# A change to a kernel

A Trainium2 kernel in Tile for eight cores. Each change is traced through the code before it is run; then its result is given, and at the end why.

## The inputs

From the reference program:

~~~python
D_MODEL = 1024
BATCH = 1
SEQ = 2048
DEPTH = 1
CHUNK = 64
Q_BLOCK = 128
EPS = 1e-6
D_MIX = D_MODEL
M_HEADS = 4
M_WIDTH = D_MIX // 2
M_HEAD_DIM = M_WIDTH // M_HEADS
CONV_WIDTH = 4
A_HEADS = 4
A_WIDTH = D_MIX - M_WIDTH
A_HEAD_DIM = A_WIDTH // A_HEADS
A_QK_DIM = A_HEAD_DIM // 2
IN_SIZES = (2 * M_WIDTH, M_WIDTH, M_WIDTH, M_HEADS, M_HEADS, A_WIDTH, A_WIDTH, A_WIDTH)
IN_COLS = sum(IN_SIZES)
IN_SPLITS = tuple(int(s) for s in np.cumsum(IN_SIZES)[:-1])
N_GROUPS = 4
EXPERTS_PER_GROUP = 8
N_EXPERTS = N_GROUPS * EXPERTS_PER_GROUP
TOP_K = 2
D_EXPERT = D_MODEL // 2
MOE_BLOCK = 256
kernel_name = 'hymba_mlstm_diffattn_hmoe_block'
_drawn_inputs = setup_float32
def setup_float32(seed: int = 0) -> dict:
    key = jax.random.key(0)
    ks = jax.random.split(key, 24)
    nrm = jax.random.normal
    f32 = jnp.float32
    L = DEPTH
    gain = lambda k, n: 1.0 + 0.01 * nrm(k, (L, n), f32)
    return {
        'x': nrm(ks[0], (BATCH, SEQ, D_MODEL), f32),
        'norm1_w': gain(ks[1], D_MODEL),
        'w_in': nrm(ks[2], (L, D_MODEL, IN_COLS), f32) * D_MODEL ** -0.5,
        'b_igate': 0.1 * nrm(ks[3], (L, M_HEADS), f32),
        'b_fgate': jnp.linspace(3.0, 6.0, M_HEADS, dtype=f32)[None, :] + 0.1 * nrm(ks[4], (L, M_HEADS), f32),
        'conv_w': nrm(ks[5], (L, CONV_WIDTH, 2 * M_WIDTH), f32) * CONV_WIDTH ** -0.5,
        'conv_b': 0.01 * nrm(ks[6], (L, 2 * M_WIDTH), f32),
        'm_norm_w': gain(ks[7], M_HEAD_DIM),
        'q_norm_w': gain(ks[8], A_QK_DIM),
        'k_norm_w': gain(ks[9], A_QK_DIM),
        'lambda_q1': 0.1 * nrm(ks[10], (L, A_QK_DIM), f32),
        'lambda_k1': 0.1 * nrm(ks[11], (L, A_QK_DIM), f32),
        'lambda_q2': 0.1 * nrm(ks[12], (L, A_QK_DIM), f32),
        'lambda_k2': 0.1 * nrm(ks[13], (L, A_QK_DIM), f32),
        'a_norm_w': gain(ks[14], A_HEAD_DIM),
        'w_out': nrm(ks[15], (L, D_MIX, D_MODEL), f32) * D_MIX ** -0.5,
        'norm2_w': gain(ks[16], D_MODEL),
        'w_group': nrm(ks[17], (L, D_MODEL, N_GROUPS), f32) * D_MODEL ** -0.5,
        'b_group': 0.01 * nrm(ks[18], (L, N_GROUPS), f32),
        'w_expert': nrm(ks[19], (L, D_MODEL, N_EXPERTS), f32) * D_MODEL ** -0.5,
        'b_expert': 0.01 * nrm(ks[20], (L, N_EXPERTS), f32),
        'w_gate': nrm(ks[21], (L, N_EXPERTS, D_MODEL, D_EXPERT), f32) * D_MODEL ** -0.5,
        'w_up': nrm(ks[22], (L, N_EXPERTS, D_MODEL, D_EXPERT), f32) * D_MODEL ** -0.5,
        'w_down': nrm(ks[23], (L, N_EXPERTS, D_EXPERT, D_MODEL), f32) * D_EXPERT ** -0.5,
    }
def setup_float32(seed=0):
    import zlib
    import numpy as np
    out = dict(_drawn_inputs(seed))
    spreads = {}
    factors = {'b_igate': 64.0,
     'conv_b': 4.506,
     'm_norm_w': 3.869,
     'q_norm_w': 5.106,
     'k_norm_w': 4.231,
     'lambda_q1': 5.857,
     'a_norm_w': 4.498,
     'norm2_w': 3.208,
     'b_group': 5.835,
     'b_expert': 4.807}
    for name, (base, spread) in spreads.items():
        noise = np.random.default_rng([zlib.crc32(name.encode()), seed]).standard_normal(out[name].shape)
        drawn = base * np.exp(spread * noise) if base else spread * noise
        out[name] = __import__('jax').numpy.asarray(drawn.astype(out[name].dtype))
    for name, factor in factors.items():
        out[name] = (out[name] * factor).astype(out[name].dtype)
    return out
def setup_inputs():
    return {k: jnp.asarray(v).astype(jnp.bfloat16) for k, v in setup_float32(0).items()}
~~~

## The kernel

This version passes the check below. Parts that the changes do not touch are left out, as marked.

~~~python
import math
from contextlib import ExitStack
import concourse.bass as bass
from concourse import mybir
A = mybir.AluOpType
AF = mybir.ActivationFunctionType
AX = mybir.AxisListType
F32 = mybir.dt.float32
BF = mybir.dt.bfloat16
F16 = mybir.dt.float16
I32 = mybir.dt.int32
U32 = mybir.dt.uint32
# ... lines 13 to 15 left out
CAP = 128
# ... lines 17 to 19 left out
def kernel(tc, ins, outs):
    nc = tc.nc
    V, S, G, T = nc.vector, nc.scalar, nc.gpsimd, nc.tensor
# ... lines 23 to 26 left out
    def dump(name, ap, shape, dt=F32):
        if DBG:
            d = nc.dram_tensor("dbg_" + name, list(shape), dt, kind="Internal")
            dma(out=d[tuple(slice(None) for _ in shape)], in_=ap)
    xall = [nc.dram_tensor(f"xall{a}", [1024, 1024], BF, kind="Internal") for a in range(2)]
    pc = [nc.dram_tensor(f"pc{a}", [1024, 1024], BF, kind="Internal") for a in range(2)]
    es = ExitStack()
    with es:
# ... lines 35 to 37 left out
        def pst(tag, shape, dt=F32):
            return ps.tile(shape, dt, name="ps_" + tag, tag=tag)
        identf = per.tile([128, 128], F32, name="identf")
        G.memset(identf[:], 0.0)
        G.affine_select(out=identf[:], in_=identf[:], compare_op=A.not_equal, fill=1.0, base=0, pattern=[[-1, 128]], channel_multiplier=1)
        identb = per.tile([128, 128], BF, name="identb")
# ... lines 44 to 51 left out
        G.affine_select(out=us[:], in_=onesf[:], compare_op=A.is_gt, fill=0.0, base=0, pattern=[[1, 128]], channel_multiplier=-1)
        cmask = per.tile([128, 4, 128], BF, name="cmask")
        G.memset(cmask[:], 0.0)
        G.affine_select(out=cmask[:], in_=cmask[:], compare_op=A.is_ge, fill=NEG, base=0, pattern=[[0, 4], [1, 128]], channel_multiplier=-1)
# ... lines 56 to 62 left out
        G.iota(iota8[:], pattern=[[1, 8]], base=0, channel_multiplier=0, allow_small_or_imprecise_dtypes=True)
# ... lines 64 to 66 left out
        V.tensor_copy(pidf[:], iota8[:, bass.ds(pid, 1)])
        i88 = per.tile([128, 4], F32, name="i88")
        V.tensor_scalar(out=i88[:], in0=iota8[:, 0:4], scalar1=8.0, scalar2=None, op0=A.mult)
        pg4 = per.tile([128, 4], F32, name="pg4")
        V.tensor_scalar(out=pg4[:], in0=i88[:], scalar1=pidf[:], scalar2=None, op0=A.add)
        usm1 = per.tile([128, 128], F16, name="usm1")
        V.tensor_scalar(out=usm1[:], in0=us[:], scalar1=-1.0, scalar2=None, op0=A.add)
        def rsqrt_into(outt, x, scale, eps, n):
            t = sm.tile([128, 16], F32, name="rst", tag="rst")
            V.tensor_scalar(out=t[:, 0:n], in0=x, scalar1=scale, scalar2=eps, op0=A.mult, op1=A.add)
            G.tensor_tensor(out=outt, in0=t[:, 0:n], in1=mhalf[:, 0:n], op=A.pow)
        def run(*gens):
            for g in gens:
                for _ in g:
                    pass
        def step(g, n=1):
            for _ in range(n):
                next(g, None)
        ENG = {mybir.EngineType.PE, mybir.EngineType.DVE, mybir.EngineType.Activation, mybir.EngineType.Pool}
# ... lines 86 to 94 left out
        def load_x(i):
            t = pb2.tile([128, 1024], BF, name="xin", tag="xin", bufs=6)
            dma(out=t[:], in_=x[i * 128:(i + 1) * 128, :])
            xts.append(t)
        load_x(0)
        vr = per.tile([28, 128], BF, name="vr")
        dma(out=vr[0:8, :], in_=ins["norm1_w"][0].rearrange("(k p) -> k p", p=128))
        wv = ins["w_in"][0].rearrange("(k p) n -> p k n", p=128)
        wA = pP.tile([128, 8, 386], BF, name="wA")
        wG = pP.tile([128, 8, 8], BF, name="wG")
        wB = pP.tile([128, 8, 256], BF, name="wB")
        dma(out=wA[:, :, 0:64], in_=wv[:, :, bass.ds(pid * 64 + 2056, 64)])
        dma(out=wA[:, :, 64:128], in_=wv[:, :, bass.ds(pid * 64 + 2568, 64)])
        dma(out=wG[:], in_=wv[:, :, 2048:2056])
        dma(out=wA[:, :, 130:258], in_=wv[:, :, bass.ds(head * 128 + 3080, 128)])
        dma(out=wA[:, :, 258:322], in_=wv[:, :, bass.ds(pid * 64 + 1024, 64)])
        dma(out=wA[:, :, 322:386], in_=wv[:, :, bass.ds(pid * 64 + 1536, 64)])
        for i in range(1, 4):
            load_x(i)
        dma(out=wB[:, :, 0:128], in_=wv[:, :, bass.ds(head * 128, 128)])
        dma(out=wB[:, :, 128:256], in_=wv[:, :, bass.ds(head * 128 + 512, 128)])
        bqk = pP.tile([128, 2, 64], BF, name="bqk")
        dma(out=bqk[:, 0, :], in_=ins["q_norm_w"][0].partition_broadcast(128))
        dma(out=bqk[:, 1, :], in_=ins["k_norm_w"][0].partition_broadcast(128))
        dma(out=vr[16:20, :], in_=ins["conv_w"][0][:, bass.ds(head * 128, 128)])
        dma(out=vr[20:24, :], in_=ins["conv_w"][0][:, bass.ds(head * 128 + 512, 128)])
        dma(out=vr[24:25, :], in_=ins["conv_b"][:, bass.ds(head * 128, 128)])
        dma(out=vr[25:26, :], in_=ins["conv_b"][:, bass.ds(head * 128 + 512, 128)])
# ... lines 123 to 127 left out
        bgt = per.tile([128, 2, 4], BF, name="bgt")
        dma(out=bgt[:, 0, :], in_=ins["b_igate"][0].partition_broadcast(128))
        dma(out=bgt[:, 1, :], in_=ins["b_fgate"][0].partition_broadcast(128))
        lamv = pP.tile([128, 4, 64], BF, name="lamv")
        for k, nme in enumerate(["lambda_q1", "lambda_k1", "lambda_q2", "lambda_k2"]):
            dma(out=lamv[:, k, :], in_=ins[nme][0].partition_broadcast(128))
        brb = per.tile([128, 36], BF, name="brb")
        dma(out=brb[:, 0:4], in_=ins["b_group"][0].partition_broadcast(128))
        dma(out=brb[:, 4:36], in_=ins["b_expert"][0].partition_broadcast(128))
        w2b = per.tile([128, 1024], BF, name="w2b")
        dma(out=w2b[:], in_=ins["norm2_w"][0].partition_broadcast(128))
        wrb = per.tile([128, 8, 36], BF, name="wrb")
        dma(out=wrb[:, :, 0:4], in_=ins["w_group"][0].rearrange("(k p) n -> p k n", p=128))
        dma(out=wrb[:, :, 4:36], in_=ins["w_expert"][0].rearrange("(k p) n -> p k n", p=128))
        xo = per.tile([128, 2, 1024], BF, name="xo")
        for a in range(2):
            dma(out=xo[:, a, :], in_=x[bass.ds(pid * 128 + a * 1024, 128), :])
        eg, eu, ed = {}, {}, {}
        def load_expert(pool, g, which="gu", gate=False):
            for nme, key, dct in (("g", "w_gate", eg), ("u", "w_up", eu)):
                if nme in which:
                    t = pool.tile([128, 8, 512], BF, name=f"e{nme}{g}")
                    if gate:
                        G.tensor_copy(t[0:1, 0, 0:1], rcv[1][0:1, 0, 0:1])
                    dma(out=t[:], in_=ins[key][0][bass.ds(pid + 8 * g, 1)].rearrange("e (k p) f -> p (e k) f", p=128))
                    dct[g] = t
        def load_down(pool, g):
            td = pool.tile([128, 4, 1024], BF, name=f"ed{g}")
            dma(out=td[:], in_=ins["w_down"][0][bass.ds(pid + 8 * g, 1)].rearrange("e (k p) f -> p (e k) f", p=128))
            ed[g] = td
        x1 = [per.tile([128, 1024], F32, name=f"x1{a}") for a in range(2)]
        zt = x1[0][:, 0:512].bitcast(BF)
        V.memset(x1[0][:, 0:512], 0.0)
        vc = per.tile([128, 28], F32, name="vc")
        pv = pst("tp", [128, 28], BF)
# ... lines 163 to 165 left out
        V.tensor_scalar(out=w1s[:], in0=vc[:, 0:8], scalar1=32.0, scalar2=None, op0=A.mult)
# ... lines 167 to 176 left out
        def small_vectors():
            pv = pst("tp", [128, 28], BF)
# ... lines 179 to 185 left out
            V.tensor_reduce(out=lsum[:], in_=lp[:], axis=AX.X, op=A.add)
            S.activation(out=lexp[:], in_=lsum[:], func=AF.Exp)
            V.scalar_tensor_tensor(out=neglam[:], in0=lexp[:, 1:2], scalar=-(0.8 - 0.6), in1=lexp[:, 0:1], op0=A.add, op1=A.subtract)
            V.tensor_copy(gb[:].unsqueeze(2), bgt[:, :, bass.ds(head, 1)])
            V.tensor_copy(brt[:], brb[:])
            for kt in range(8):
                G.tensor_scalar(out=wr[:, kt, :], in0=wrb[:, kt, :], scalar1=vc[:, 8 + kt:9 + kt], scalar2=None, op0=A.mult)
        oh8 = pP.tile([8, 4, 128], F16, name="oh8")
        oh8s = pP.tile([8, 4], F32, name="oh8s")
        V.tensor_reduce(out=oh8s[:], in_=identf[0:8, 0:8].rearrange("p (j h) -> p j h", h=2), axis=AX.X, op=A.add)
# ... lines 196 to 207 left out
        def stage_x(g):
            xTg = pb2.tile([128, 8, 512], BF, name="xT", tag="xT")
            xT.append(xTg)
            for j in range(4):
                i = 4 * g + j
                pt = pst("tp", [128, 8, 128], BF)
# ... lines 214 to 216 left out
                junk = pb2.tile([128, 1024], BF, name="junk", tag="junk")
# ... lines 218 to 221 left out
            G.tensor_tensor(out=rs[:, 4 * g:4 * g + 4], in0=t4[:], in1=mhalf[:, 0:4], op=A.pow)
            rhl = pb2.tile([128, 4, 2], F16, name="rhl", tag="rhl")
            V.tensor_copy(rhl[:, :, 0], rs[:, 4 * g:4 * g + 4])
            V.tensor_tensor(out=rhl[:, :, 1], in0=rs[:, 4 * g:4 * g + 4], in1=rhl[:, :, 0], op=A.subtract)
# ... lines 226 to 244 left out
        def stage_qk(g):
# ... lines 246 to 250 left out
            V.tensor_reduce(out=s8[:], in_=sq[:].rearrange("p j c f -> p (j c) f"), axis=AX.X, op=A.add)
# ... lines 252 to 255 left out
            G.tensor_tensor(out=rn[:], in0=s8[:], in1=mhalf[:, 0:8], op=A.pow)
# ... lines 257 to 260 left out
            G.tensor_tensor(out=qw[:], in0=qn[:, :, 0, :], in1=wqk[:].unsqueeze(1).to_broadcast([128, 4, 64]), op=A.mult)
# ... lines 262 to 265 left out
            SD.append(SDg)
            S.activation(out=SB[:], in_=qn[:, :, 1, :].unsqueeze(2).to_broadcast([128, 4, 2, 64]), func=AF.Copy, scale=8.0)
            S.activation(out=SA[:, :, 0, :], in_=qw[:], func=AF.Copy, scale=8.0)
            G.memset(SC[:, :, 64:65], 1.0)
            V.scalar_tensor_tensor(out=SC[:, :, 0:64], in0=qn[:, :, 1, :], scalar=8.0, in1=SB[:, :, 0, :], op0=A.mult, op1=A.subtract)
            V.scalar_tensor_tensor(out=SA[:, :, 1, :], in0=qw[:], scalar=8.0, in1=SA[:, :, 0, :], op0=A.mult, op1=A.subtract)
            G.tensor_copy(SDg[:, :, 0:64], SA[:, :, 0, :])
            QKg = pB.tile([128, 2, 512], F16, name=f"QK{g}")
            KBg = pB.tile([65, 512], F16, name=f"KB{g}")
            QK.append(QKg); KB.append(KBg)
# ... lines 276 to 313 left out
        def attn_max(g, tag="mm"):
            nmx = pB.tile([128, 4, 4], F32, name="nmx", tag="nmx", bufs=2)
            for j in range(4):
                nch = g + 1
                for c in range(nch):
# ... lines 319 to 323 left out
                    V.tensor_reduce(out=nmx[:, j, c:c + 1], in_=pS[:, 0:w], axis=AX.X, op=A.max, negate=True)
            V.tensor_reduce(out=SD[g][:, :, 64:65], in_=nmx[:, :, 0:g + 1], axis=AX.X, op=A.min)
# ... lines 326 to 332 left out
        def attn(g, lo=0, hi=99):
            QBg = QBs[g]
            if lo == 0:
                pos_[g] = [pst("o", [128, 2, 129]) for _ in range(2)]
# ... lines 337 to 370 left out
        V.tensor_copy(wA[:, :, 128:129], wG[:, :, bass.ds(head, 1)])
        V.tensor_copy(wA[:, :, 129:130], wG[:, :, bass.ds(head + 4, 1)])
        for kt in range(8):
            V.tensor_scalar(out=whi[:, kt, :], in0=wA[:, kt, :], scalar1=w1s[:, kt:kt + 1], scalar2=None, op0=A.mult)
            V.scalar_tensor_tensor(out=wlo[:, kt, :], in0=wA[:, kt, 0:130], scalar=w1s[:, kt:kt + 1], in1=whi[:, kt, 0:130], op0=A.mult, op1=A.subtract)
        for kt in range(8):
            G.tensor_scalar(out=wB16[:, kt, :], in0=wB[:, kt, :], scalar1=w1s[:, kt:kt + 1], scalar2=None, op0=A.mult)
        G.memset(vx[:, :, 128:129], 1.0)
        G.memset(mm[:, :, 0, 64:65], 1.0)
        for s_ in range(2):
            G.memset(pre[s_][:, 0:3], 0.0)
# ... lines 382 to 400 left out
        V.scalar_tensor_tensor(out=fab[:], in0=gif[:, 1, :], scalar=-1.0, in1=gif[:, 1, :], op0=A.mult, op1=A.min)
# ... lines 402 to 405 left out
        V.scalar_tensor_tensor(out=gif[:, 1, :], in0=gif[:, 1, :], scalar=0.0, in1=fl[:], op0=A.min, op1=A.subtract)
# ... lines 407 to 413 left out
        V.tensor_tensor_scan(out=bi[:], data0=gr[:, 1, :], data1=zer16[0:16, :], initial=0.0, op0=A.add, op1=A.add)
# ... lines 415 to 418 left out
        V.tensor_scalar(out=R3[:, 2, :], in0=bi[:], scalar1=off[:], scalar2=None, op0=A.add)
        V.tensor_tensor(out=R3[:, 0, :], in0=gr[:, 0, :], in1=R3[:, 2, :], op=A.subtract)
        cm = pB.tile([16, 128], F32, name="cm")
        V.tensor_tensor_scan(out=cm[:], data0=R3[:, 0, :], data1=R3[:, 0, :], initial=0.0, op0=A.max, op1=A.max)
# ... lines 423 to 428 left out
        V.tensor_tensor_scan(out=mrw[:, 1:17], data0=trow[:], data1=trow[:], initial=0.0, op0=A.max, op1=A.max)
# ... lines 430 to 433 left out
        V.tensor_scalar(out=R3[:, 1, :], in0=cm[:], scalar1=mpc[:], scalar2=None, op0=A.max)
        nml = pB.tile([16, 2, 128], F16, name="nml")
        V.tensor_scalar(out=nml[:, 0, :], in0=R3[:, 1, :], scalar1=-1.0, scalar2=None, op0=A.mult)
        V.scalar_tensor_tensor(out=nml[:, 1, :], in0=R3[:, 1, :], scalar=-1.0, in1=nml[:, 0, :], op0=A.mult, op1=A.subtract)
# ... lines 438 to 448 left out
        V.tensor_scalar(out=ab[:], in0=tok[:, 0, :], scalar1=LSC, scalar2=None, op0=A.add)
        ge = pB.tile([128, 4, 16], F32, name="ge")
        V.tensor_tensor(out=ge[:, 0, :], in0=tok[:, 0, :], in1=mbc[:, 1:17], op=A.subtract)
        V.scalar_tensor_tensor(out=ge[:, 1, :], in0=mbc[:, 0:16], scalar=LSC, in1=tok[:, 1, :], op0=A.add, op1=A.subtract)
        V.tensor_tensor(out=ge[:, 2, :], in0=mbc[:, 0:16], in1=mbc[:, 1:17], op=A.subtract)
        V.scalar_tensor_tensor(out=ge[:, 3, :], in0=tok[:, 2, :], scalar=-1.0, in1=tok[:, 1, :], op0=A.mult, op1=A.subtract)
        V.tensor_scalar(out=ge[:, 3, :], in0=ge[:, 3, :], scalar1=85.0, scalar2=None, op0=A.min)
# ... lines 456 to 472 left out
        pM = es.enter_context(tc.sbuf_pool(name="pM", bufs=1))
        pd2 = es.enter_context(tc.sbuf_pool(name="pd2", bufs=2))
        esC = ExitStack()
        pC = esC.enter_context(tc.sbuf_pool(name="pC", bufs=2))
        wo = pC.tile([128, 8, 1024], BF, name="wo", bufs=1)
# ... lines 478 to 480 left out
        def mlstm(g):
# ... lines 482 to 492 left out
            for j in range(4):
# ... lines 494 to 501 left out
                Chs.append((Ch, C))
# ... lines 503 to 546 left out
        h2 = [per.tile([128, 1024], BF, name=f"h2{a}") for a in range(2)]
# ... lines 548 to 558 left out
        def c1(a):
            rv = rcv[a][:].rearrange("p (h c) f -> p h c f", c=2)
            of = pC.tile([128, 4, 128], F32, name="of", tag="of", bufs=1)
# ... lines 562 to 566 left out
            for k in range(2):
                V.tensor_reduce(out=s8[:, 4 * k:4 * k + 4], in_=sqa[:, k].rearrange("p (h f) -> p h f", h=4), axis=AX.X, op=A.add)
            rn = pC.tile([128, 8], F32, name="rnc", tag="rn")
            rsqrt_into(rn[:], s8[:], 1.0 / 128, EPS, 8)
            yield
# ... lines 572 to 577 left out
        def c23(a):
# ... lines 579 to 585 left out
            yield
# ... lines 587 to 595 left out
            for n in range(2):
                px = pst("mm", [128, 512])
                for kt in range(8):
                    T.matmul(px[:], lhsT=hT[:, kt, :], rhs=wo[:, kt, n * 512:(n + 1) * 512], start=(kt == 0), stop=(kt == 7))
                ns = slice(n * 512, (n + 1) * 512)
                V.tensor_tensor(out=x1[a][:, ns], in0=px[:], in1=xo[:, a, ns], op=A.add)
                S.activation(out=junk[:, ns], in_=x1[a][:, ns], func=AF.Square, accum_out=s2[:, n:n + 1])
                if n == 0:
                    yield
            x1t(0)
            yield
            x1t(1)
            s2s = pC.tile([128, 1], F32, name="s2s", tag="s2s")
            V.tensor_tensor(out=s2s[:], in0=s2[:, 0:1], in1=s2[:, 1:2], op=A.add)
            r2 = pC.tile([128, 1], F32, name="r2", tag="r2")
            rsqrt_into(r2[:], s2s[:], 1.0 / 1024, EPS, 1)
            for n in range(2):
                ns = slice(n * 512, (n + 1) * 512)
                V.scalar_tensor_tensor(out=h2[a][:, ns], in0=x1[a][:, ns], scalar=r2[:], in1=w2b[:, ns], op0=A.mult, op1=A.mult)
                if n == 0:
                    exchange_h2(a, 0)
            yield
            pl = pst("mm", [128, 36])
            for kt in range(8):
                T.matmul(pl[:], lhsT=x1T[:, kt, :], rhs=wr[:, kt, :], start=(kt == 0), stop=(kt == 7))
            V.scalar_tensor_tensor(out=gp[:, 0:4], in0=pl[:, 0:4], scalar=r2[:], in1=brt[:, 0:4], op0=A.mult, op1=A.add)
            lg = pC.tile([128, 32], F32, name="lg", tag="lg")
            V.scalar_tensor_tensor(out=lg[:], in0=pl[:, 4:36], scalar=r2[:], in1=brt[:, 4:36], op0=A.mult, op1=A.add)
            m8 = pC.tile([128, 8], F32, name="m8", tag="m8")
            V.max(out=m8[:], in_=gp[:])
            i8 = pC.tile([128, 8], U32, name="i8", tag="i8")
            V.max_index(out=i8[:], in_max=m8[:], in_values=gp[:])
            nm = pC.tile([128, 1], F32, name="nm", tag="nm")
            V.tensor_scalar(out=nm[:], in0=m8[:, 0:1], scalar1=-1.0, scalar2=None, op0=A.mult)
            ee = pC.tile([128, 4], F32, name="ee", tag="ee")
            sg = pC.tile([128, 1], F32, name="sg", tag="sg")
            S.activation(out=ee[:], in_=gp[:, 0:4], func=AF.Exp, bias=nm[:], accum_out=sg[:])
            g8 = pC.tile([128, 1], F32, name="g8", tag="g8")
            V.tensor_scalar(out=g8[:], in0=i8[:, 0:1], scalar1=8.0, scalar2=None, op0=A.mult)
            ohg = pC.tile([128, 4], F32, name="ohg", tag="ohg")
            V.tensor_scalar(out=ohg[:], in0=i88[:], scalar1=g8[:], scalar2=None, op0=A.is_equal)
            el = pC.tile([128, 4, 8], F32, name="el", tag="el")
            V.tensor_tensor(out=el[:], in0=lg[:].rearrange("p (g e) -> p g e", g=4), in1=ohg[:].unsqueeze(2).to_broadcast([128, 4, 8]), op=A.mult)
            e8 = pC.tile([128, 8], F32, name="e8", tag="e8")
            V.tensor_reduce(out=e8[:], in_=el[:].rearrange("p g e -> p e g"), axis=AX.X, op=A.add)
            t8 = pC.tile([128, 8], F32, name="t8", tag="t8")
            V.max(out=t8[:], in_=e8[:])
            dd = pC.tile([128, 1], F32, name="dd", tag="dd")
            V.tensor_tensor(out=dd[:], in0=t8[:, 1:2], in1=t8[:, 0:1], op=A.subtract)
            S.activation(out=dd[:], in_=dd[:], func=AF.Exp)
            j8 = pC.tile([128, 8], U32, name="j8", tag="j8")
            V.max_index(out=j8[:], in_max=t8[:], in_values=e8[:])
            V.tensor_scalar(out=rt[a][:, 0:2], in0=j8[:, 0:2], scalar1=g8[:], scalar2=None, op0=A.add)
            dv = pC.tile([128, 1], F32, name="dv", tag="dv")
            V.scalar_tensor_tensor(out=dv[:], in0=dd[:], scalar=1.0, in1=sg[:], op0=A.add, op1=A.mult)
            V.reciprocal(rt[a][:, 2:3], dv[:])
            V.tensor_tensor(out=rt[a][:, 3:4], in0=rt[a][:, 2:3], in1=dd[:], op=A.mult)
            exchange_rt(a)
            exchange_h2(a, 1)
        def exchange_h2(a, n):
            ns = slice(n * 512, (n + 1) * 512)
            xo_v = xall[a][:, ns].rearrange("(r p) d -> p r d", r=8)
            with tc.collective(replica_groups=GROUPS, shared_outs=[xall[a][:, ns]], sems=1) as cc:
                inc = cc.remote_dma_broadcast_einops(xo_v, h2[a][:, ns], remote_sem=cc.sems[0], repeat="R p d -> S p R d")
                cc.wait_inc(cc.sems[0], inc, acquire=[xall[a][:, ns]])
        def exchange_rt(a):
            with tc.collective(replica_groups=GROUPS, shared_outs=[rall[:, a]], sems=1, stream="rt") as cc:
                inc = cc.remote_dma_broadcast_einops(rall[:, a], rt[a][:], remote_sem=cc.sems[0], repeat="R p e -> S p R e")
                cc.wait_inc(cc.sems[0], inc, acquire=[rall[:, a]])
        iot = pM.tile([128, 4 * CAP], F16, name="iot")
        G.iota(iot[:], pattern=[[301, 4], [1, CAP]], base=1, channel_multiplier=0, allow_small_or_imprecise_dtypes=True)
        goff = pM.tile([128, 4], F32, name="goff")
        G.iota(goff[:], pattern=[[301, 4]], base=1, channel_multiplier=0, allow_small_or_imprecise_dtypes=True)
        rstm = pM.tile([128, 4, 8], F32, name="rstm")
        V.memset(rstm[:], 1.0)
        V.memset(rstm[:, :, 0:1], 0.0)
        val = pM.tile([128, 2, 8, 4], F16, name="val")
        G.iota(val[:, :, :, 0], pattern=[[0, 2], [128, 8]], base=0, channel_multiplier=1, allow_small_or_imprecise_dtypes=True)
        G.memset(val[:, :, :, 3:4], 1.0)
        io7 = pM.tile([128, 4, 7], F32, name="io7")
        G.iota(io7[:], pattern=[[0, 4], [128, 7]], base=128, channel_multiplier=0, allow_small_or_imprecise_dtypes=True)
        def slot_index(a, psl, nb, pool, sfx=""):
# ... lines 678 to 695 stand in the diff
            eq = mt("eq", [128, 2, 4, 8])
            V.tensor_tensor(out=eq[:], in0=ra[:, :, 0:2].rearrange("p t k -> p k t").unsqueeze(2).to_broadcast([128, 2, 4, 8]),
                            in1=pg4[:].unsqueeze(1).unsqueeze(3).to_broadcast([128, 2, 4, 8]), op=A.is_equal)
            mk = mt("mk", [128, 4, 8], F16)
            V.tensor_tensor(out=mk[:], in0=eq[:, 0], in1=eq[:, 1], op=A.add)
            incl = mt("incl", [128, 4, 8], F16)
            mkf = mk[:].rearrange("p g t -> p (g t)")
            V.tensor_tensor_scan(out=incl[:].rearrange("p g t -> p (g t)"), data0=rstm[:].rearrange("p g t -> p (g t)"), data1=mkf, initial=0.0, op0=A.mult, op1=A.add)
            pcu = pst(tag, [128, 4, 9])
            T.matmul(pcu[:, :, 0:8], lhsT=onesh[:], rhs=incl[:], start=True, stop=False, skip_group_check=True)
            T.matmul(pcu[:, :, 0:8], lhsT=usm1[:], rhs=mk[:], start=False, stop=True, skip_group_check=True)
            T.matmul(pcu[:, :, 8:9], lhsT=onesh[:], rhs=incl[:, :, 7:8], start=False, stop=True, skip_group_check=True)
            eqw = mt("eqw", [128, 2, 4, 8])
            V.tensor_tensor(out=eqw[:], in0=ra[:, :, 2:4].rearrange("p t k -> p k t").unsqueeze(2).to_broadcast([128, 2, 4, 8]), in1=eq[:], op=A.mult)
            ws = mt("ws", [128, 8])
            V.tensor_reduce(out=ws[:], in_=eqw[:].rearrange("p k g t -> p t (k g)"), axis=AX.X, op=A.add)
            V.tensor_scalar(out=va[:, :, 1], in0=ws[:], scalar1=0.5, scalar2=None, op0=A.mult)
            V.scalar_tensor_tensor(out=va[:, :, 2], in0=ws[:], scalar=0.5, in1=va[:, :, 1], op0=A.mult, op1=A.subtract)
            yield
            key = mt("key", [128, 4, 8])
            V.scalar_tensor_tensor(out=key[:], in0=pcu[:, :, 0:8], scalar=300.0, in1=goff[:].unsqueeze(2).to_broadcast([128, 4, 8]), op0=A.min, op1=A.add)
            V.tensor_tensor(out=key[:], in0=key[:], in1=mk[:], op=A.mult)
            sl = mt("sl", [128, 8])
            V.tensor_reduce(out=sl[:], in_=key[:].rearrange("p g t -> p t g"), axis=AX.X, op=A.add)
            psl = pst(tag, [128, 4, 4])
            for t in range(8):
                oh = pd2.tile([128, 4 * CAP], F16, name="oh", tag="oh", bufs=2)
                V.tensor_scalar(out=oh[:], in0=iot[:], scalar1=sl[:, t:t + 1], scalar2=None, op0=A.is_equal)
                for sb in range(4):
                    T.matmul(psl[:, sb, :], lhsT=oh[:, sb * 128:(sb + 1) * 128], rhs=va[:, t, :], start=(t == 0 and sb == 0), stop=(t == 7), skip_group_check=True)
# ... lines 726 to 768 stand in the diff
            pu_ = pst("s", [128, 4, CAP])
            for f in range(4):
                for kt in range(8):
                    T.matmul(pg_[:, f, :], lhsT=wg[:, kt, f * 128:(f + 1) * 128], rhs=xgT[:, kt, :], start=(kt == 0), stop=(kt == 7))
                for kt in range(8):
                    T.matmul(pu_[:, f, :], lhsT=wu[:, kt, f * 128:(f + 1) * 128], rhs=xgT[:, kt, :], start=(kt == 0), stop=(kt == 7))
                yield
                if f % 2 == 1:
                    fs = slice(f - 1, f + 1)
                    sl_ = pd2.tile([128, 2, CAP], F32, name="sl_", tag="sl_")
                    S.activation(out=sl_[:], in_=pg_[:, fs, :], func=AF.Tanh, scale=0.5)
                    V.scalar_tensor_tensor(out=sl_[:], in0=sl_[:], scalar=1.0, in1=pg_[:, fs, :], op0=A.add, op1=A.mult)
                    V.tensor_tensor(out=hid[:, fs, :], in0=pu_[:, fs, :], in1=sl_[:], op=A.mult)
                    yield
        def down(key, a, wd, sidx, wsl):
            hid = hids[key]
            y = pd2.tile([128, 1024], BF, name="yo", tag="yo")
            for n in range(2):
                py = pst("o", [128, 512])
                for f in range(4):
                    T.matmul(py[:], lhsT=hid[:, f, :], rhs=wd[:, f, n * 512:(n + 1) * 512], start=(f == 0), stop=(f == 3))
                if n == 0:
                    S.activation(out=y[:, 0:512], in_=py[:], func=AF.Copy, scale=wsl)
                    yield
                else:
                    V.tensor_scalar(out=y[:, 512:1024], in0=py[:], scalar1=wsl, scalar2=None, op0=A.mult)
# ... lines 795 to 806 stand in the diff
                oh = pd2.tile([128, 4 * CAP], F16, name="oh", tag="oh", bufs=2)
                V.tensor_scalar(out=oh[:, 0:128], in0=iot[:, 0:128], scalar1=sls[:, t:t + 1], scalar2=None, op0=A.is_equal)
                T.matmul(psl[:, 0, :], lhsT=oh[:, 0:128], rhs=val[:, a, t, :], start=(t == 0), stop=(t == 7))
# ... lines 810 to 829 stand in the diff
            V.tensor_scalar(out=gs[:, 1:2], in0=cb[:, 4:5], scalar1=1.0, scalar2=5.0, op0=A.is_gt, op1=A.mult)
            V.scalar_tensor_tensor(out=gs[:, 0:1], in0=gf[:], scalar=1.0, in1=gs[:, 0:1], op0=A.add, op1=A.mult)
# ... lines 832 to 862 stand in the diff
            with tc.collective(replica_groups=GROUPS, shared_outs=[rp[0][:], rp[1][:]], sems=2) as cc:
                incs = [cc.remote_dma_broadcast_einops(rp[n][:], src[:, :, n * 512:(n + 1) * 512], remote_sem=cc.sems[n], rearrange="R p S d -> S p R d") for n in range(2)]
                for n in range(2):
                    cc.wait_inc(cc.sems[n], incs[n], acquire=[rp[n][:]])
            return rp
        def ret_sum(a, rp):
            fo = [pR.tile([128, 512], BF, name=f"fo{a}{n}", tag=f"fo{n}") for n in range(2)]
            for n in range(2):
                pf = pst("o", [128, 512])
                for r in range(8):
                    T.matmul(pf[:], lhsT=identb[:], rhs=rp[n][:, r, :], start=(r == 0), stop=(r == 7))
                V.tensor_tensor(out=fo[n][:], in0=pf[:], in1=x1[a][:, n * 512:(n + 1) * 512], op=A.add)
            return fo
        def ret_out(a, rp):
            ev = [pR.tile([128, 8, 512], BF, name=f"ev{a}{n}", tag=f"ev{n}") for n in range(2)]
            fo = ret_sum(a, rp)
            with tc.collective(replica_groups=GROUPS, shared_outs=[ev[0][:], ev[1][:]], sems=2, stream="ret") as cc:
                incs = [cc.remote_dma_broadcast_einops(ev[n][:], fo[n][:], remote_sem=cc.sems[n], repeat="R p d -> S p R d") for n in range(2)]
                for n in range(2):
                    cc.wait_inc(cc.sems[n], incs[n], acquire=[ev[n][:]])
            for n in range(2):
                dma(out=out[0, a * 1024:(a + 1) * 1024, n * 512:(n + 1) * 512].rearrange("(r p) d -> p r d", r=8), in_=ev[n][:])
        exchange_in(0)
        attn_max(2)
        run(c1(0))
        attn(2, 0, 6)
        run(c23(0))
        attn(2, 6)
# ... lines 891 to 896 stand in the diff
        exchange_in(1)
        esB.close()
        pD = es.enter_context(tc.sbuf_pool(name="pD", bufs=1, side="right", reuse_waits="tile"))
        with tc.manual_schedule(engines=ENG):
            load_expert(pD, 2, "u", gate=True)
# ... lines 902 to 912 stand in the diff
            step(u[1], 3)
            run(k1)
            step(u[1], 3)
# ... lines 916 to 963 stand in the diff
~~~

## The check

Each version is built for the chip and then run in the instruction-level simulator with its race detector on. The run must end, and the outputs must be finite and agree with the reference within bounds. A version can fail by a data race, a semaphore race, a deadlock, NaN or inf, wrong values, a read of memory that it has not written, or a refusal by the build. The simulator fills memory that was never written with NaN and refuses most reads of bytes that still belong to an earlier tile. Tile gives a tile its slot at its first write; tiles of one tag take their slots in the order in which the code first writes them, while other ready work may be reordered; a deadlock over slots is found when the kernel is built.

## Change 1, to the kernel above

~~~diff
--- before.py
+++ after.py
@@ -678,18 +678,20 @@
             idx = pool.tile([128, nb], I32, name=f"idx{a}_{nb}{sfx}", tag=f"idx{a}_{nb}{sfx}", bufs=1)
             V.tensor_copy(idx[:], psl[:, :, 0])
             return idx
-        def finish_slots(a, psl, nb, pool, sfx=""):
-            sv = pool.tile([128, nb, 4], F32, name=f"sv{a}_{nb}{sfx}", tag=f"sv{a}_{nb}{sfx}", bufs=1)
+        def finish_slots(psl, nb, pool, sidx, wsl, sfx=""):
+            sv = pool.tile([128, nb, 4], F32, name=f"sv{nb}{sfx}", tag=f"sv{nb}{sfx}", bufs=1)
             V.tensor_copy(sv[:], psl[:])
-            sif = pool.tile([128, nb], F32, name=f"sif{a}_{nb}{sfx}", tag=f"sif{a}_{nb}{sfx}", bufs=1)
+            sif = pool.tile([128, nb], F32, name=f"sif{nb}{sfx}", tag=f"sif{nb}{sfx}", bufs=1)
             V.tensor_scalar(out=sif[:], in0=sv[:, :, 3], scalar1=-4096.0, scalar2=4096.0, op0=A.mult, op1=A.add)
-            sidx = pool.tile([128, nb], I32, name=f"sidx{a}_{nb}{sfx}", tag=f"sidx{a}_{nb}{sfx}", bufs=1)
             V.tensor_tensor(out=sidx[:], in0=sif[:], in1=sv[:, :, 0], op=A.add)
-            wsl = pool.tile([128, nb], F32, name=f"wsl{a}_{nb}{sfx}", tag=f"wsl{a}_{nb}{sfx}", bufs=1)
             V.tensor_tensor(out=wsl[:], in0=sv[:, :, 1], in1=sv[:, :, 2], op=A.add)
-            return sidx, wsl
         disp = {}
+        def dispatch_tiles(a):
+            mt = lambda name, shape, dt=F32: pM.tile(shape, dt, name=f"{name}{a}")
+            disp[a] = dict(xg=[pd2.tile([128, 1024], BF, name="xg", tag="xg", bufs=4) for _ in range(4)], sidx=mt("sidx", [128, 4], I32),
+                           wsl=mt("wsl", [128, 4]), cb=mt("cb", [128, 5]), nxi=mt("nxi", [128, 1], I32), osl=mt("osl", [128, 8]))
         def dispatch(a, tag):
+            o = disp[a]
             mt = lambda name, shape, dt=F32: pM.tile(shape, dt, name=name, tag=name, bufs=1)
             ra = rall[:, a]
             va = val[:, a]
@@ -726,43 +728,40 @@
                 if t == 3:
                     yield
             idx = slot_index(a, psl, 4, pM)
-            xg = []
             for g in range(4):
-                t = pd2.tile([128, 1024], BF, name="xg", tag="xg", bufs=4)
-                G.indirect_dma_start(out=t[:], out_offset=None, in_=xall[a][:, :], in_offset=bass.IndirectOffsetOnAxis(ap=idx[:, g:g + 1], axis=0))
-                xg.append(t)
-            disp[a] = (None, xg)
+                G.indirect_dma_start(out=o["xg"][g][:], out_offset=None, in_=xall[a][:, :], in_offset=bass.IndirectOffsetOnAxis(ap=idx[:, g:g + 1], axis=0))
             yield
-            slots = finish_slots(a, psl, 4, pM)
+            finish_slots(psl, 4, pM, o["sidx"], o["wsl"])
             pos = mt("pos", [128, 4, 9])
             V.tensor_copy(pos[:], pcu[:])
-            ex = mt(f"ex{a}", [128, 4, 7])
+            ex = mt("ex", [128, 4, 7])
             V.tensor_tensor(out=ex[:], in0=pos[:, :, 8:9].to_broadcast([128, 4, 7]), in1=io7[:], op=A.is_gt)
-            nbx = mt(f"nbx{a}", [128, 4])
+            nbx = mt("nbx", [128, 4])
             V.tensor_reduce(out=nbx[:], in_=ex[:], axis=AX.X, op=A.add)
-            cb = mt(f"cb{a}", [128, 5])
+            cb = o["cb"]
             V.memset(cb[:, 0:1], 0.0)
             V.tensor_tensor_scan(out=cb[:, 1:5], data0=nbx[:], data1=zer16[:, 0:4], initial=0.0, op0=A.add, op1=A.add)
-            nxi = mt(f"nxi{a}", [128, 1], I32)
+            nxi = o["nxi"]
             V.tensor_copy(nxi[:], cb[:, 4:5])
-            ox = mt(f"ox{a}", [128, 4, 8])
+            ox = mt("ox", [128, 4, 8])
             V.scalar_tensor_tensor(out=ox[:], in0=pos[:, :, 0:8], scalar=float(CAP), in1=mk[:], op0=A.is_ge, op1=A.mult)
-            cbs = mt(f"cbs{a}", [128, 4])
+            cbs = mt("cbs", [128, 4])
             V.tensor_scalar(out=cbs[:], in0=cb[:, 0:4], scalar1=128.0, scalar2=-127.0, op0=A.mult, op1=A.add)
-            ov = mt(f"ov{a}", [128, 4, 8])
+            ov = mt("ov", [128, 4, 8])
             V.tensor_tensor(out=ov[:], in0=pos[:, :, 0:8], in1=cbs[:].unsqueeze(2).to_broadcast([128, 4, 8]), op=A.add)
             V.tensor_tensor(out=ov[:], in0=ov[:], in1=ox[:], op=A.mult)
-            osl = mt(f"osl{a}", [128, 8])
+            osl = o["osl"]
             V.tensor_reduce(out=osl[:], in_=ov[:].rearrange("p g t -> p t g"), axis=AX.X, op=A.add)
-            disp[a] = (slots, xg, nxi, cb, osl)
         hids = {}
-        def up(key, xg, wg, wu):
-            xgT = pd2.tile([128, 8, CAP], BF, name="xgT", tag="xgT")
+        def turn(xg, tag="xgT", bufs=2):
+            xgT = pd2.tile([128, 8, CAP], BF, name=tag, tag=tag, bufs=bufs)
             pt = pst("tp", [128, 8, 128], BF)
             for kt in range(8):
                 T.transpose(pt[:, kt, :], xg[:, kt * 128:(kt + 1) * 128], identb[:])
             V.tensor_copy(xgT[:], pt[:])
-            yield
+            return xgT
+        def up(key, xgT, g):
+            wg, wu = eg[g], eu[g]
             hid = pd2.tile([128, 4, CAP], BF, name="hid", tag="hid")
             hids[key] = hid
             pg_ = pst("mm", [128, 4, CAP])
@@ -795,12 +794,10 @@
             G.indirect_dma_start(out=pc[a][:, :], out_offset=bass.IndirectOffsetOnAxis(ap=sidx, axis=0), in_=y[:], in_offset=None, bounds_check=1023, oob_is_err=False)
             yield
         def ffn_block(a, xg, g, sidx, wsl):
-            run(up("x", xg, eg[g], eu[g]), down("x", a, ed[g], sidx, wsl))
-        def ffn_up(a, g):
-            yield from up((a, g), disp[a][1][g], eg[g], eu[g])
+            run(up("x", turn(xg, "xgTx", 1), g), down("x", a, ed[g], sidx, wsl))
         def ffn_down(a, g):
-            sidx, wsl = disp[a][0]
-            yield from down((a, g), a, ed[g], sidx[:, g:g + 1], wsl[:, g:g + 1])
+            o = disp[a]
+            yield from down((a, g), a, ed[g], o["sidx"][:, g:g + 1], o["wsl"][:, g:g + 1])
         def overflow_slots(a, sls, sfx=""):
             psl = pst("mm", [128, 1, 4])
             for t in range(8):
@@ -810,20 +807,22 @@
             idx = slot_index(a, psl, 1, pM, sfx)
             xg = pd2.tile([128, 1024], BF, name="xg5" + sfx, tag="yo" if sfx else "xg5", bufs=2 if sfx else 1)
             G.indirect_dma_start(out=xg[:], out_offset=None, in_=xall[a][:, :], in_offset=bass.IndirectOffsetOnAxis(ap=idx[:, 0:1], axis=0))
-            slots = finish_slots(a, psl, 1, pM, sfx)
-            return slots, xg
+            sidx = pM.tile([128, 1], I32, name=f"osidx{a}{sfx}", tag=f"osidx{a}{sfx}", bufs=1)
+            wsl = pM.tile([128, 1], F32, name=f"owsl{a}{sfx}", tag=f"owsl{a}{sfx}", bufs=1)
+            finish_slots(psl, 1, pM, sidx, wsl, sfx)
+            return (sidx, wsl), xg
         def block_group(a, ctr):
             gq = pM.tile([128, 4], F32, name="gq", tag="gq", bufs=1)
             if ctr is None:
-                V.tensor_scalar(out=gq[:], in0=disp[a][3][:, 1:5], scalar1=0.0, scalar2=None, op0=A.is_le)
+                V.tensor_scalar(out=gq[:], in0=disp[a]["cb"][:, 1:5], scalar1=0.0, scalar2=None, op0=A.is_le)
             else:
-                V.tensor_scalar(out=gq[:], in0=disp[a][3][:, 1:5], scalar1=128.0, scalar2=ctr, op0=A.mult, op1=A.is_le)
+                V.tensor_scalar(out=gq[:], in0=disp[a]["cb"][:, 1:5], scalar1=128.0, scalar2=ctr, op0=A.mult, op1=A.is_le)
             gf = pM.tile([128, 1], F32, name="gf", tag="gf", bufs=1)
             V.tensor_reduce(out=gf[:], in_=gq[:], axis=AX.X, op=A.add)
             return gf
         def overflow_prep(a):
-            _, _, nxi, cb, osl = disp[a]
-            slots, xg = overflow_slots(a, osl)
+            cb = disp[a]["cb"]
+            slots, xg = overflow_slots(a, disp[a]["osl"])
             gf = block_group(a, None)
             gs = pM.tile([128, 2], F32, name="gs", tag="gs", bufs=1)
             V.tensor_scalar(out=gs[:, 0:1], in0=cb[:, 4:5], scalar1=1.0, scalar2=None, op0=A.is_equal)
@@ -832,31 +831,34 @@
             si = pM.tile([128, 1], I32, name=f"si{a}")
             V.tensor_tensor(out=si[:], in0=gs[:, 0:1], in1=gs[:, 1:2], op=A.add)
             return slots, xg, si
-        def overflow(a, prep):
-            _, _, nxi, cb, osl = disp[a]
-            (sidx, wsl), xg, si = prep
-            sel = nc.values_load(si[0:1, 0:1], min_val=0, max_val=5)
-            for arm in tc.Switch(sel, 6):
-                if arm == 0:
-                    continue
-                if arm < 5:
-                    g = arm - 1
-                    ffn_block(a, xg, g, sidx[:, 0:1], wsl[:, 0:1])
-                    continue
-                n = nc.values_load(nxi[0:1, 0:1], min_val=0, max_val=8)
-                ctr = pM.tile([128, 1], F32, name=f"ctr{a}")
-                V.memset(ctr[:], 0.0)
-                with tc.For_i(0, n, 1):
-                    sls = pM.tile([128, 8], F32, name="sls", tag="sls", bufs=1)
-                    V.tensor_scalar(out=sls[:], in0=osl[:], scalar1=ctr[:], scalar2=None, op0=A.subtract)
-                    gf = block_group(a, ctr[:])
-                    gi = pM.tile([128, 1], I32, name="gi", tag="gi", bufs=1)
-                    V.tensor_copy(gi[:], gf[:])
-                    (sidx2, wsl2), xg2 = overflow_slots(a, sls, "L")
-                    gv = nc.values_load(gi[0:1, 0:1], min_val=0, max_val=3)
-                    for g in tc.Switch(gv, 4):
-                        ffn_block(a, xg2, g, sidx2[:, 0:1], wsl2[:, 0:1])
-                    V.tensor_scalar(out=ctr[:], in0=ctr[:], scalar1=128.0, scalar2=None, op0=A.add)
+        def more_blocks(a):
+            o = disp[a]
+            n = nc.values_load(o["nxi"][0:1, 0:1], min_val=0, max_val=8)
+            ctr = pM.tile([128, 1], F32, name=f"ctr{a}")
+            V.memset(ctr[:], 0.0)
+            with tc.For_i(0, n, 1):
+                sls = pM.tile([128, 8], F32, name="sls", tag="sls", bufs=1)
+                V.tensor_scalar(out=sls[:], in0=o["osl"][:], scalar1=ctr[:], scalar2=None, op0=A.subtract)
+                gf = block_group(a, ctr[:])
+                gi = pM.tile([128, 1], I32, name="gi", tag="gi", bufs=1)
+                V.tensor_copy(gi[:], gf[:])
+                (sidx2, wsl2), xg2 = overflow_slots(a, sls, "L")
+                gv = nc.values_load(gi[0:1, 0:1], min_val=0, max_val=3)
+                for g in tc.Switch(gv, 4):
+                    ffn_block(a, xg2, g, sidx2[:, 0:1], wsl2[:, 0:1])
+                V.tensor_scalar(out=ctr[:], in0=ctr[:], scalar1=128.0, scalar2=None, op0=A.add)
+        def select(prep):
+            return nc.values_load(prep[2][0:1, 0:1], min_val=0, max_val=5)
+        def switch(a, prep, sel, work):
+            (sidx, wsl), xg5, _ = prep
+            for arm in tc.Switch(sel, 6, hint=f"ov{a}"):
+                with tc.manual_schedule(engines=ENG):
+                    if 1 <= arm <= 4:
+                        work(lambda: up("x", turn(xg5, "xgTx", 1), arm - 1), down("x", a, ed[arm - 1], sidx[:, 0:1], wsl[:, 0:1]))
+                    else:
+                        work(None, None)
+                if arm == 5:
+                    more_blocks(a)
         def ret_in(a):
             rp = [pR.tile([128, 8, 512], BF, name=f"rp{a}{n}", tag=f"rp{n}") for n in range(2)]
             src = pc[a][:, :].rearrange("(s p) d -> p s d", s=8)
@@ -891,6 +893,7 @@
         attn_max(3)
         mlstm(2)
         mlstm(3)
+        dispatch_tiles(0)
         run(dispatch(0, "mm"))
         prep0 = overflow_prep(0)
         attn(3)
@@ -902,11 +905,12 @@
             load_down(pD, 2)
             load_expert(pD, 3)
             load_down(pD, 3)
-            u = [ffn_up(0, g) for g in range(4)]
-            d = [ffn_down(0, g) for g in range(4)]
+            xg = disp[0]["xg"]
+            xt0 = turn(xg[0])
+            xt1 = turn(xg[1])
+            u = [up((0, 0), xt0, 0), up((0, 1), xt1, 1)]
+            d = [ffn_down(0, g) for g in range(2)]
             k1, k2 = c1(1), c23(1)
-            step(u[0])
-            step(u[1])
             step(u[0], 3)
             step(k1)
             step(u[0], 3)
@@ -916,48 +920,65 @@
             step(k2)
             run(d[0])
             step(k2, 2)
-            step(u[2])
+            xt2 = turn(xg[2])
             step(k2)
             step(d[1])
+            sel0 = select(prep0)
+            tc.switch_hint({e: sel0 for e in ENG}, 6, label="ov0")
             run(k2)
-            step(u[2], 3)
             run(d[1])
-            step(u[2], 3)
-            step(u[3])
+            xt3 = turn(xg[3])
+        dispatch_tiles(1)
+        def work0(xup, xdown):
+            u2, u3 = up((0, 2), xt2, 2), up((0, 3), xt3, 3)
+            d2 = ffn_down(0, 2)
             dp = dispatch(1, "tp")
+            step(u2, 3)
             step(dp)
-            step(d[2])
+            step(u2, 2)
             step(dp)
-            step(u[3])
+            step(u2)
+            step(u3)
             step(dp)
-            step(u[3], 2)
-            run(d[2])
-            step(u[3], 3)
+            step(u3, 2)
+            run(d2)
+            step(u3, 3)
             run(dp)
-            run(d[3])
-        overflow(0, prep0)
+            if xup:
+                run(xup())
+            run(ffn_down(0, 3))
+            if xup:
+                run(xdown)
+        switch(0, prep0, sel0, work0)
         esC.close()
         pR = es.enter_context(tc.sbuf_pool(name="pR", bufs=1, reuse_waits="tile"))
         rp = ret_in(0)
         with tc.manual_schedule(engines=ENG):
-            u = [ffn_up(1, g) for g in range(4)]
-            d = [ffn_down(1, g) for g in range(4)]
-            step(u[0])
-            step(u[1])
-            step(u[0], 3)
-            step(u[0], 3)
+            xg = disp[1]["xg"]
+            xt0 = turn(xg[0])
+            xt1 = turn(xg[1])
+            u = [up((1, 0), xt0, 0), up((1, 1), xt1, 1)]
+            run(u[0])
             prep1 = overflow_prep(1)
-            step(u[1], 6)
+            run(u[1])
+            sel1 = select(prep1)
             ret_out(0, rp)
-            step(u[2])
-            run(d[0])
-            step(u[2], 3)
-            step(u[3])
-            step(u[2], 3)
-            run(d[1])
-            step(u[3], 6)
-            run(d[2])
-            run(d[3])
-        overflow(1, prep1)
+            xt2 = turn(xg[2])
+            run(ffn_down(1, 0))
+            u2 = up((1, 2), xt2, 2)
+            step(u2, 3)
+            xt3 = turn(xg[3])
+            tc.switch_hint({e: sel1 for e in ENG}, 6, label="ov1")
+            step(u2, 3)
+            run(ffn_down(1, 1))
+        def work1(xup, xdown):
+            run(up((1, 3), xt3, 3))
+            run(ffn_down(1, 2))
+            if xup:
+                run(xup())
+            run(ffn_down(1, 3))
+            if xup:
+                run(xdown)
+        switch(1, prep1, sel1, work1)
         rp = ret_in(1)
         ret_out(1, rp)
~~~

### Trace

1. Diff, in order.
 - `finish_slots` writes caller-owned `sidx`/`wsl`; `sv`, `sif` lose `a` from their tags.
 - `dispatch_tiles(a)` makes four `xg` tiles (tag bufs=4) and `sidx`, `wsl`, `cb`, `nxi`, `osl`.
 - `dispatch` writes those; `pos`, `ex`, `nbx`, `ox`, `cbs`, `ov` share tags over both halves.
 - `turn` splits the transposes from `up` (PSUM tag `tp`, SBUF tag `xgT` bufs=2, or `xgTx` bufs=1).
 - `ffn_block`, `ffn_down`, `overflow_slots`, `block_group`, `overflow_prep` read the dictionary.
 - `overflow` becomes `more_blocks`, `select`, `switch`; `switch` traces `work` once in each of six arms.
 - Half 0: `u2`, `u3`, `dispatch(1)`, `d2` and down 3 move into the arms.
 - Half 1: up (1,3), down (1,2) and down (1,3) move into the arms; up (1,2) stays in front.

2. Small tiles. Are `sidx`, `wsl`, `cb`, `nxi`, `osl` written before being read? In `dispatch`, `finish_slots(psl, 4, pM, o["sidx"], o["wsl"])`, `V.memset(cb[:, 0:1], 0.0)` with the scan into `cb[:, 1:5]`, `V.tensor_copy(nxi[:], cb[:, 4:5])` and the reduce into `osl` write every column. For a=1 each arm runs `dispatch` to its end (`run(dp)`), so whichever arm executes fills them. Closed. `overflow_slots` writes its own `osidx`/`owsl` through `finish_slots` before returning them.

3. Shared scratch tags. Does `ex` or `pos` of half 0 remain live when half 1 writes it? Every read is inside the same `dispatch` call, and `prep0` reads only `cb` and `osl` from the dictionary. Closed.

4. `xg`, four slots. Half 0 fills them with gathers. `turn(xg[0])` to `turn(xg[3])` all stand in front of `switch(0, ...)`, so each old tile has its last reader before the arm. The half 1 tiles are first written inside arm 0 and written again in the other arms, under the same tile objects; later reads come after the switch. `xg5` has its own tag, and its readers are in switch 0 arms 1 to 4, before `prep1`.

5. `xgT`, two slots. `up` now has six yields: one after each f, and one more after f=1 and f=3. The kept `step(u[0], 3)` twice reach yield six, so all matmuls reading `xt0` precede `xt2 = turn(xg[2])`. `u[1]` gets 3+3 likewise, before `xt3`. In half 1, `run(u[0])` and `run(u[1])` precede `xt2` and `xt3`. Inside an arm `xt2` and `xt3` may both be held because other arms read them too; the overflow block's transposes use `xgTx`, one separate slot. Closed for `xgT`.

6. Late binding. `lambda: up("x", turn(xg5, "xgTx", 1), arm - 1)` is called while the same arm is traced, and `down("x", ...)` reads `hids[key]` only on its first step, which comes after `run(xup())`. Correct expert and tile.

7. `hid`, two slots, half 0. In front: (0,0) and (0,1); `run(d[0])` and `run(d[1])` end both before the switch. In arm 1: (0,2) takes slot A, (0,3) slot B. `run(d2)` is this arm's last reader of A, and that tile was created in this arm by `up((0, 2), xt2, 2)`. Then `run(xup())` writes `hid` "x": slot A is free. Down (0,3) frees B, `xdown` frees A. In arm 2 new tiles are created the same way. Closed.

8. `hid`, half 1. In front: (1,0) in A, (1,1) in B. `run(ffn_down(1, 0))` frees A; `u2` steps 3+3 and writes (1,2) into A. `run(ffn_down(1, 1))` frees B. So (1,2) enters the switch live, one tile made outside, with `run(ffn_down(1, 2))` traced in all six arms.

9. Arm 0: (1,3) takes B, down (1,2) reads A, `xup` is None, down (1,3) reads B and frees it. Tile A still has readers in arms 1 to 5.

10. Arm 1: `run(up((1, 3), xt3, 3))` makes a fresh (1,3) in B. Down (1,2) reads A, but A's tile has five accesses in all after arm 0, four of them in arms 2 to 5; a release that depends on all accessors cannot come inside arm 1. Then `run(xup())` first writes `hid` "x", a third tile of a two-slot tag. Is B free? Its reader is `run(ffn_down(1, 3))`, written after `xup`, inside `tc.manual_schedule(engines=ENG)`, so it is not moved in front. A waits for later arms; B waits for an instruction behind the blocked one.

11. Does another line give the third slot? `pd2.tile([128, 4, CAP], BF, name="hid", tag="hid")` has no `bufs`, and `pd2` is opened with `bufs=2`. The `xgTx` slot serves only the transposes. Arm 5 would not block: down (1,2) there is the last reader of A before `more_blocks`. Arms 1 to 4 stand earlier.

12. Remaining places. `yo` tiles are created and scattered within one arm or before it. PSUM tag `tp` serves `dispatch(1, "tp")` and then `turn(xg5)` after `run(dp)`. In the code moved into the arms the `G.` calls are only indirect DMAs, no PSUM operand. The bank counts of `pst` tags are in left-out lines.

13. Forecast: the fault met first is the slot cycle on tag `hid` in arm 1 of the second switch. It holds whatever path the data would choose, since all arms are traced, and would be found while building. The one doubt is whether a release is made separately per exclusive arm; no printed line does so.

Verdict before the run: it deadlocks (chance of passing: 21 in 100).

### Result

The version deadlocked.

~~~text
concourse.bass_interp.DeadlockException: Deadlock detected!
Tile hid_6256 (needed by I-6294, InstTensorTensor from kernel.py::780) is waiting for a slot of tag 'hid' (without tag= or offset=, a tile's tag is its name) of pool 'pd2' (bufs=2); all of that tag's slots are held by hid_5906, hid_6154.
If the tiles on a line above must be live at the same time, raise bufs= for their tag or give some of them another tag.
Core 0, ins I-6303, InstMatmult from kernel.py::773 deadlocked waiting for instruction I-6294, InstTensorTensor from kernel.py::780 to complete in instruction I-6303
Core 0, ins I-6304, InstMatmult from kernel.py::773 deadlocked waiting for instruction I-6294, InstTensorTensor from kernel.py::780 to complete in instruction I-6304
Core 0, ins I-6304, InstMatmult from kernel.py::773 deadlocked waiting for instruction I-6303, InstMatmult from kernel.py::773 to start in instruction I-6304
Core 0, ins I-6305, InstMatmult from kernel.py::773 deadlocked waiting for instruction I-6304, InstMatmult from kernel.py::773 to start in instruction I-6305
Core 0, ins I-6308, InstMatmult from kernel.py::773 deadlocked waiting for instruction I
~~~

## Trying a fix

Step 10 found it: hid_5906 matches (1,2), hid_6154 arm 1's (1,3), and hid_6256, written at line 780, the overflow block's "x". The message's tail is cut. Running down (1,3) before `xup()` frees a slot; a third slot would rest on unprinted space.

~~~diff
--- before.py
+++ after.py
@@ -975,8 +975,7 @@
             run(up((1, 3), xt3, 3))
             run(ffn_down(1, 2))
+            run(ffn_down(1, 3))
             if xup:
                 run(xup())
-            run(ffn_down(1, 3))
-            if xup:
                 run(xdown)
         switch(1, prep1, sel1, work1)
~~~

The (1,3) tile belongs to one arm and now has its last reader before the overflow block writes "x", so two `hid` slots suffice while (1,2) stays held. The first switch carries no `hid` tile into its arms. No memory is added. The remaining risk is a second fault hidden by the build's stop, such as a race on tiles first written inside arms or a PSUM tag with left-out counts. Chance of passing: 77 in 100.

The patched version deadlocked.

~~~text
concourse.bass_interp.DeadlockException: Deadlock detected!
Tile hid_7211 (needed by I-7126, BassTileLoopBlock from kernel.py::839) is waiting for a slot of tag 'hid' (without tag= or offset=, a tile's tag is its name) of pool 'pd2' (bufs=2); only 1 of that tag's slots is held (by hid_5906), but this control-flow block can't start until as many are free as its body uses.
If the tiles on a line above must be live at the same time, raise bufs= for their tag or give some of them another tag.
Core 0, ins I-8848, BassTileRelease from test.py::544 deadlocked waiting for instruction I-7608, InstTensorScalarPtr from kernel.py::849 to complete in instruction I-8848
Core 0 deadlocked waiting for tile slot hid_7211 (space=SB, bytes=131072, tag=Some("hid_pd2_1386")) in instruction I-7126
~~~

### A second try, on top of the first

The first cycle is gone, but the patch fell short: it kept (1,2) in `hid` across the switch, and that shows a second fault. The block at line 839 is arm 5's `tc.For_i(0, n, 1)` in `more_blocks`. Its inner `tc.Switch(gv, 4)` traces `up("x", ...)` four times. The block must find as many free `hid` slots as its body uses; one of two is held, by hid_5906, so the body likely counts two. Step 11's claim that arm 5 would not block fails: down (1,2) stands before the loop, yet the slot is still held. Moving `run(ffn_down(1, 2))` into the arms set this off. One repair is to end tile (1,2) before the switch, as (0,0) and (0,1) end before the first. Then (1,3) and "x" also fit in the change's original order, which is restored.

~~~diff
--- before.py
+++ after.py
@@ -972,10 +972,11 @@
             step(u2, 3)
             run(ffn_down(1, 1))
+            run(ffn_down(1, 2))
         def work1(xup, xdown):
             run(up((1, 3), xt3, 3))
-            run(ffn_down(1, 2))
+            if xup:
+                run(xup())
             run(ffn_down(1, 3))
             if xup:
-                run(xup())
                 run(xdown)
         switch(1, prep1, sel1, work1)
~~~

No `hid` tile now enters the second switch. Arms 1 to 4 make two, and arm 5 ends its only one before the loop, so both slots are free there, as in the first switch, which raised no message. `xt3` stays held, but the loop turns into `xgTx`, a separate tag. Memory is unchanged. The remaining risk is a race, or a fault that the build has not yet reached. Chance of passing: 82 in 100.

The patched version passed the check.

The patched version passed, so a `hid` count that the check accepts is confirmed; it was not run on a chip. The patch cures the fault for the check and gives up one part of the change: down (1,2) no longer stands in the arms. The first try's forecast, "two `hid` slots suffice while (1,2) stays held", was false: it holds for arms 1 to 4, but arm 5's loop block was refused. That the body counts two slots stays a reading of the message.

## Why change 1 failed

By the language's rule a release depends on all accessors of a tile, so a tile written before a switch and read in every arm keeps its slot through the earlier arms. In arm 1 that tile and (1,3) fill both slots, and down (1,3), which would free one, stands behind the overflow block's first write of a third tile. The second run's message shows (1,2) still held in the last arm too, at a loop written after that arm's own down (1,2). Before the change, all of half 1's ups and downs stood in front of `overflow(1, prep1)`. No `hid` tile entered its arms, and each `ffn_block` ran its up and its down to the end.

The second rule comes from the second run's message: a loop block can start only when as many slots of a tag are free as its body uses, and here the body's `hid` tiles stand in exclusive arms of `tc.Switch(gv, 4)`. One of the two slots was free and the block was refused, so its body must count more than one. A tile that the arm no longer needs for its own work, but that is still held, counts against the block. With (1,2) ended before the switch, both slots are free at the loop.

On a chip. The build stops while the instructions are being ordered, so no program exists and nothing reaches a chip.

The trace in hindsight. Step 10 decided it, on the counts of steps 8 and 9: a tile made outside with a reader in all six arms, then a third tile of a two-slot tag. One count there is false: "five accesses in all after arm 0, four of them in arms 2 to 5". The true figure is five arms, each with a whole down pass, and `down` reads `hid[:, f, :]` in 2 × 4 = 8 matmuls, so 40 reads after arm 0, 32 of them in arms 2 to 5. The finding does not depend on it.

Step 1 also has a false line: `ffn_block` and `overflow_slots` do not read the dictionary for their tiles, since the first takes them as arguments and the second makes its own `osidx` and `owsl`, as step 2 says. Nothing later rests on that line. Step 12 is inexact where it says that `yo` tiles are scattered: the loop's gathered `xg5L` also has the tag `yo`, and it is transposed, not scattered. The forecast does not rest on that either.

Step 11 is false where it says "Arm 5 would not block": the first try's run stopped at that arm's loop block. The forecast did not rest on it, but a patch that kept (1,2) across the switch did.

The doubt left in step 13, whether exclusive arms release a tile separately, is settled by the result: they did not here. The message confirms the two slots that step 11 read from `pd2`.

To carry over. When work is moved into the arms of a switch, count the slots of each tag inside one arm, and treat a tile written before the switch and read in every arm as held throughout the switch, in the last arm too. For a loop in an arm, also check that as many slots are free at its start as its body uses.
